# A change to a kernel

A Trainium2 kernel in raw Bass. Each change is traced through the code before it is run; then its result is given, and at the end why.

## The inputs

From the reference program:

~~~python
D_MODEL = 1024
BATCH = 1
SEQ = 1024
DEPTH = 1
MEM_LEN = 256
ROPE_THETA = 10000.0
MAX_POS_OFFSET = 1024
RET_HEADS = 4
RET_DK = 64
RET_DV = 64
RET_CHUNK = 128
RET_W = RET_HEADS * RET_DV
SGU_GROUPS = 4
SGU_DIM = 64
SGU_CHUNK = 128
SGU_W = SGU_GROUPS * SGU_DIM
MLA_HEADS = 8
MLA_Q_RANK = 256
MLA_KV_RANK = 128
MLA_NOPE = 64
MLA_ROPE = 32
MLA_V = 64
MLA_W = MLA_HEADS * MLA_V
ATTN_BLOCK = 128
D_MIX = RET_W + SGU_W + MLA_W
IN_COLS = 4 * RET_W + 2 * SGU_W + MLA_Q_RANK + MLA_KV_RANK + MLA_ROPE
XA_HEADS = 4
XA_DIM = 128
XA_W = XA_HEADS * XA_DIM
N_EXPERTS = 16
N_GROUPS = 4
EXPERTS_PER_GROUP = N_EXPERTS // N_GROUPS
TOP_K = 2
D_EXPERT = 256
DEEPNORM_ALPHA = (2 * DEPTH) ** 0.25
DEEPNORM_BETA = (8 * DEPTH) ** -0.25
LN_EPS = 1e-5
kernel_name = 'hybrid_retention_sgu_mla_moe'
~~~

The reference program's inputs, by name, type and shape:

~~~text
x: float32 [1, 1024, 1024]
mem: float32 [1, 256, 1024]
positions: int32 [1, 1024]
w_in: float32 [1, 1024, 1952]
w_out: float32 [1, 1024, 1024]
sgu_ln_g: float32 [1, 256]
sgu_ln_b: float32 [1, 256]
sgu_w: float32 [1, 4, 128, 128]
sgu_b: float32 [1, 4, 128]
mla_q_norm_g: float32 [1, 256]
mla_w_uq: float32 [1, 256, 768]
mla_kv_norm_g: float32 [1, 128]
mla_w_ukv: float32 [1, 128, 1024]
xa_wq: float32 [1, 1024, 512]
xa_wk: float32 [1, 1024, 512]
xa_wv: float32 [1, 1024, 512]
xa_wo: float32 [1, 512, 1024]
ln_mix_g: float32 [1, 1024]
ln_mix_b: float32 [1, 1024]
ln_xa_g: float32 [1, 1024]
ln_xa_b: float32 [1, 1024]
ln_moe_g: float32 [1, 1024]
ln_moe_b: float32 [1, 1024]
router_w: float32 [1024, 16]
router_bias: float32 [16]
expert_w_gate: float32 [1, 16, 1024, 256]
expert_w_up: float32 [1, 16, 1024, 256]
expert_w_down: float32 [1, 16, 256, 1024]
~~~

## The kernel

This version passes the check below. Parts that the changes do not touch are left out, as marked.

~~~python
import math
import concourse.bass as bass
import numpy as np
from concourse import mybir
f32 = mybir.dt.float32
f32r = mybir.dt.float32r
i32 = mybir.dt.int32
bf16 = mybir.dt.bfloat16
ACT = mybir.ActivationFunctionType
ALU = mybir.AluOpType
AX = mybir.AxisListType
P = 128
# ... lines 13 to 16 left out
RH, RD = 4, 64
# ... lines 18 to 27 left out
CAP = 176
SLOTS = NE * CAP
NOWHERE = 65535
ROW = D + NE + 4
# ... lines 32 to 47 left out
def constants():
# ... lines 49 to 53 left out
    for h in range(RH):
# ... lines 55 to 58 left out
        rows = slice(RD * (h % 2), RD * (h % 2) + RD)
        c[rows, C_QDEC + P * (h // 2):C_QDEC + P * (h // 2) + P] = np.exp(lg[h] * (r + 1))[None, :]
        c[rows, C_ST + h // 2] = np.exp(lg[h] * P)
# ... lines 62 to 69 left out
    def at(name, kib, shape, dt=f32):
        return nc.alloc_sbuf_tensor_at(name, shape, dt, offset=SBUF_BASE + int(kib * 1024))
# ... lines 72 to 74 left out
def project(nc, k):
    at, A = k.at, k.dram
# ... lines 77 to 101 left out
    EARLY, LATE = slice(0, HALF), slice(HALF, S)
# ... lines 103 to 119 left out
    with nc.psum_tensor("unit_ps", [P, 4, 512], f32) as ps, \
# ... lines 121 to 167 left out
        def _(act):
            def split_w(c, s):
# ... lines 170 to 173 left out
                act.activation(whi[:, s, 0:w], wraw[:, s, 0:w], ACT.Copy).then_inc(w_hi_done, 1)
            def split_late(s):
                act.wait_ge(x_late_loaded[s % RAWX], 16 * (s // RAWX + 1))
                act.activation(xhi[:, s, LATE], xraw[:, s % RAWX, LATE], ACT.Copy).then_inc(x_late_hi_done, 1)
            for s in range(KD):
                act.wait_ge(x_loaded[s % RAWX], 16 * (s // RAWX + 1))
                act.activation(xhi[:, s, EARLY], xraw[:, s % RAWX, EARLY], ACT.Copy).then_inc(x_hi_done, 1)
# ... lines 181 to 190 left out
            for u, (c, t) in enumerate(units):
# ... lines 192 to 194 left out
                if c == CH_VG:
                    act.activation(k.rv[:, t, :], ps[:, b, 0:RW], ACT.Copy).then_inc(act_part, 1)
# ... lines 197 to 199 left out
                elif c == CH_UV:
                    act.activation(k.su[:, t, :], ps[:, b, 0:SW], ACT.Copy).then_inc(act_part, 1)
# ... lines 202 to 208 left out
        def _(pe):
            def part(u, s):
# ... lines 211 to 216 left out
                hi, lo = xhi[:, s, t * P:(t + 1) * P], xlo[:, s, t * P:(t + 1) * P]
                o = ps[:, b, 0:w]
                pe.matmul(o, hi, whi[:, s, 0:w], start=(s == 0), stop=False)
                pe.matmul(o, hi, wlo[:, s, 0:w], start=False, stop=False)
                last = pe.matmul(o, lo, whi[:, s, 0:w], start=False, stop=(s == KD - 1))
# ... lines 222 to 234 left out
        def _(dve):
# ... lines 236 to 240 left out
            def split_w(c, s):
# ... lines 242 to 244 left out
                dve.tensor_tensor(wlo[:, s, 0:w], wraw[:, s, 0:w], whi[:, s, 0:w].bitcast(f32), ALU.subtract)\
                   .then_inc(w_lo_done, 1)
            def reduce_angles(s):
# ... lines 248 to 256 left out
                elif s == 3:
                    link(dve.tensor_scalar(turns[:], ang[:], 1.0 / (2 * math.pi), magic, ALU.mult, ALU.add))
                    link(dve.tensor_scalar(turns[:], turns[:], magic, None, ALU.subtract))
# ... lines 260 to 275 left out
            def split_late(s):
                dve.wait_ge(x_late_hi_done, s + 1)
                dve.tensor_tensor(xlo[:, s, LATE], xraw[:, s % RAWX, LATE], xhi[:, s, LATE].bitcast(f32), ALU.subtract)\
                   .then_inc(x_late_lo_done, 1)
            for s in range(KD):
                dve.wait_ge(x_hi_done, s + 1)
                dve.tensor_tensor(xlo[:, s, EARLY], xraw[:, s % RAWX, EARLY], xhi[:, s, EARLY].bitcast(f32), ALU.subtract)\
# ... lines 283 to 291 left out
            for u, (c, t) in enumerate(units):
# ... lines 293 to 302 left out
                if c == CH_QK:
# ... lines 304 to 310 left out
                    dve.tensor_tensor(o4[:, :, 0, :], a4[:, :, 0, :], b4[:, :, 1, :], ALU.subtract)
                    link(dve.tensor_tensor(o4[:, :, 1, :], b4[:, :, 0, :], a4[:, :, 1, :], ALU.add))
                elif c == CH_LAT:
# ... lines 314 to 317 left out
                    dve.tensor_tensor(k.kr[:, t, 0:16], ta[:, 0:16], tb[:, 16:32], ALU.subtract)
# ... lines 319 to 323 left out
                elif c == CH_UV:
# ... lines 325 to 328 left out
                    dve.tensor_scalar(ta[:, 0:SW], ps[:, b, SW:2 * SW], mv[:, 0:1], rs[:, 0:1], ALU.subtract, ALU.mult)\
# ... lines 330 to 357 left out
def prepare(nc, k):
    at, A, cst = k.at, k.dram, k.cst
# ... lines 360 to 374 left out
    on = at("ret_on", 99, [P, RH, RD])
# ... lines 376 to 404 left out
    with nc.psum_tensor("banks2", [P, 8, 512], f32) as ps, \
# ... lines 406 to 415 left out
        def _(pe):
# ... lines 417 to 431 left out
            for t in range(NT):
# ... lines 433 to 444 left out
                for h in (0, 2, 1, 3):
                    r = slice(RD * (h % 2), RD * (h % 2) + RD)
# ... lines 447 to 488 left out
        def _(act):
            def copy_latents(t):
                act.wait_ge(lat_t, t + 1)
                act.activation(lat[:, t % 2, :], ps[:, 0, 0:QR + KVR], ACT.Copy).then_inc(lat_copied, 1)
# ... lines 493 to 495 left out
                act.activation(qkt[:, t % 2, :], ps[:, 1, :], ACT.Copy).then_inc(qk_copied, 1)
            copy_latents(0)
            for t in range(NT):
                tok = slice(t * P, (t + 1) * P)
                act.wait_ge(v_sum, t + 1)
                act.activation(k.v[:, t, :], ps[:, 2, :], ACT.Copy).then_inc(v_copied, 1)
                act.wait_ge(q_sum, t + 1)
                act.activation(qtok[:, t % 2, :, 0:NOPE].rearrange("p (j h) d -> p j h d", j=2),
                               ps[:, 3:5, 0:HD].rearrange("p j (h d) -> p j h d", d=MQ)[:, :, :, 0:NOPE], ACT.Copy)\
# ... lines 505 to 508 left out
                for j in range(2):
                    act.activation(k.kT[0:NOPE, j:MH:2, tok],
                                   ps[NOPE * j:NOPE * (j + 1), 5, :].rearrange("p (h t) -> p h t", t=P), ACT.Copy)\
                       .then_inc(kn_copied, 1)
                act.wait_ge(q_t, t + 1)
                for j in range(2 if t + 1 < NT else 1):
                    act.activation(k.qT[0:MQ, t, 4 * j:4 * j + 4, :],
                                   ps[0:MQ, 3 + j, :].rearrange("p (h t) -> p h t", t=P), ACT.Copy, scale=MLA_SCALE)\
                       .then_inc(qT_copied, 1)
        @block.vector
        def _(dve):
# ... lines 520 to 525 left out
            for t in range(NT):
                b = t % 2
                tok = slice(t * P, (t + 1) * P)
# ... lines 529 to 550 left out
                dve.tensor_tensor(qtok[:, b, :, NOPE:NOPE + 16], ta[:, :, 0:16], tb[:, :, 16:32], ALU.subtract)
# ... lines 552 to 562 left out
                if t + 1 < NT:
                    dve.wait_ge(kv_sum, t + 1)
                    for h in range(RH):
                        r = slice(RD * (h % 2), RD * (h % 2) + RD)
# ... lines 567 to 571 left out
                    for h in range(RH):
                        last = dve.tensor_scalar(on[:, h, :], ps[:, 7, h * RD:(h + 1) * RD], mv4[:, h, 0:1], rs4[:, h:h + 1],
                                                 ALU.subtract, ALU.mult)
# ... lines 575 to 601 left out
def mix_out(nc, k, sps, others, done):
    at, A, cst = k.at, k.dram, k.cst
# ... lines 604 to 630 left out
    class Mix:
# ... lines 632 to 668 left out
        def tensor(pe):
# ... lines 670 to 675 left out
            for t in range(NT):
# ... lines 677 to 685 left out
                for s in range(KD):
                    if t == 0:
                        pe.wait_ge(w_lo, s + 1)
                    hi, lo = mhi[:, t % 2, s, :], mlo[:, t % 2, s, :]
                    for j in range(2):
                        o, c = acc[(t + 1) % 2][:, j, :], slice(512 * j, 512 * j + 512)
                        pe.matmul(o, hi, whi[:, s, c], start=(s == 0), stop=False)
                        pe.matmul(o, hi, wlo[:, s, c], start=False, stop=False)
                        last = pe.matmul(o, lo, whi[:, s, c], start=False, stop=(s == KD - 1))
                last.then_inc(summed, 1)
        @staticmethod
        def split_high(act, s):
# ... lines 698 to 700 left out
            act.activation(whi[:, s, :], wraw[:, s, :], ACT.Copy).then_inc(w_hi, 1)
        @staticmethod
        def scalar(act):
            for t in range(NT):
# ... lines 705 to 709 left out
                act.activation(mhi[:, t % 2].rearrange("p s c -> p (s c)"), tps[:, t % 2].rearrange("p j c -> p (j c)"), ACT.Copy)\
# ... lines 711 to 720 left out
        def split_low(dve, s):
            dve.wait_ge(w_hi, s + 1)
            dve.tensor_tensor(wlo[:, s, :], wraw[:, s, :], whi[:, s, :].bitcast(f32), ALU.subtract).then_inc(w_lo, 1)
        @staticmethod
        def rest(dve, t):
            dve.wait_ge(m_hi, t + 1)
            dve.tensor_tensor(mlo[:, t % 2].rearrange("p s c -> p (s c)"), tps[:, t % 2].rearrange("p j c -> p (j c)"),
                              mhi[:, t % 2].rearrange("p s c -> p (s c)").bitcast(f32), ALU.subtract).then_inc(m_lo, 1)
        @staticmethod
        def vector(dve):
# ... lines 731 to 735 left out
            def norm(t):
                dve.wait_ge(rstd_ready, t + 1)
                link(dve.scalar_tensor_tensor(tmp[:], x1[:, t, 0:D], mv[:, t % 2, 0:1], g[:], ALU.subtract, ALU.mult))
# ... lines 739 to 772 left out
def attend(nc, k):
    at, A, cst = k.at, k.dram, k.cst
# ... lines 775 to 800 left out
        k.sem(n) for n in ("k_hi_made", "q_hi_made", "q_lo_made", "k_lo_made", "k_old_lo_made"))
    on, mv4, rs4, ret_ps = k.ret_last
    nc.clear_and_free_semaphores([s for s in k.used[:older] if s is not k.ret_rstd_ready and s is not k.early_loaded])
    with nc.psum_tensor("s_ps", [P, 2, 2, 512], f32) as sps, \
            nc.psum_tensor("t_ps", [P, 2, 512], f32) as tps, \
            nc.psum_tensor("o_ps", [P, 2, 512], f32) as ops, \
# ... lines 807 to 829 left out
        def _(pe):
            def scores(u):
# ... lines 832 to 841 left out
                for j, (h, a, z) in enumerate(parts(u)):
                    out, keys = sps[:, u % 2, j, 0:(z - a) * P], slice(a * P, z * P)
# ... lines 844 to 899 left out
        def _(act):
            def keys_high(t):
# ... lines 902 to 904 left out
                tok = slice(t * P, (t + 1) * P)
                act.activation(k_hi[0:MQ, :, tok], k.kT[0:MQ, :, tok], ACT.Copy).then_inc(k_hi_made, 1)
            def queries_high(t):
                if t - 2 >= SPLIT:
                    act.wait_ge(scored, units.index((t - 1, 0)))
                act.activation(q_hi[0:MQ, t % 2], k.qT[0:MQ, t], ACT.Copy).then_inc(q_hi_made, 1)
            early = {3: 0, 4: 1, 5: 2, 7: SPLIT}
            for u in range(len(units) + 1):
# ... lines 913 to 928 left out
                if u >= 1:
# ... lines 930 to 934 left out
                    act.activation(probT[:, v % 2, 1, 0:(z - a) * P], tps[:, 1, 0:(z - a) * P], ACT.Copy).then_inc(pT_copied_act, 1)
                if u < KEYS_EARLY:
                    act.wait_ge(keys_sum, u + 1)
                    act.activation(k.xkT[:, u, :], sps[:, 1 - u, 0, 0:MEM], ACT.Copy).then_inc(keys_taken, 1)
# ... lines 939 to 949 left out
        def _(dve):
# ... lines 951 to 961 left out
            def end_retention():
                dve.wait_ge(k.ret_rstd_ready, NT)
                for h in range(RH):
                    last = dve.tensor_scalar(on[:, h, :], ret_ps[:, 7, h * RD:(h + 1) * RD], mv4[:, h, 0:1], rs4[:, h:h + 1],
                                             ALU.subtract, ALU.mult)
# ... lines 967 to 1002 left out
        def _(pool):
            def keys_low(t):
                pool.wait_ge(k_hi_made, t + 1)
                tok = slice(t * P, (t + 1) * P)
                pool.tensor_tensor(k_lo[0:MQ, :, tok], k.kT[0:MQ, :, tok], k_hi[0:MQ, :, tok].bitcast(f32), ALU.subtract)\
                    .then_inc(k_lo_made, 1)
            def queries_low(t):
                pool.wait_ge(q_hi_made, t - SPLIT + 1)
                pool.tensor_tensor(q_lo[0:MQ, t], k.qT[0:MQ, t], q_hi[0:MQ, t % 2].bitcast(f32), ALU.subtract)\
# ... lines 1012 to 1014 left out
            for h in range(0, MH, 2):
                pool.wait_ge(scored, units.index((SPLIT - 1, h)) + 1)
                heads, tok = slice(h, h + 2), slice(0, SPLIT * P)
                pool.tensor_tensor(k_lo[0:MQ, heads, tok], k.kT[0:MQ, heads, tok], k_hi[0:MQ, heads, tok].bitcast(f32), ALU.subtract)\
# ... lines 1019 to 1027 left out
def cross_attend(nc, k):
    at, A, cst = k.at, k.dram, k.cst
# ... lines 1030 to 1080 left out
    in_first = at("in_first_expert", 73, [P, NT, CAP])
    first_ids = at("first_expert_ids", 202.5, [P, CAP])
# ... lines 1083 to 1097 left out
    flat = "p j c -> p (j c)"
    BATCHES = [(0, 4), (4, 6), (6, 8)]
    with nc.psum_tensor("x_tps", [P, 2, 512], f32) as tps, nc.psum_tensor("x_qps", [P, 512], f32) as qps, \
            nc.psum_tensor("x_sps", [P, 2, 512], f32) as sps, nc.psum_tensor("x_ops", [P, 512], f32) as ops, \
            nc.psum_tensor("x_acc", [P, 2, 512], f32) as acc, nc.Block(no_gpsimd_drain=True) as block:
        place_ps = [sps[:, 0, 0:4 * NE], qps[:, 128:128 + 2 * NE], qps[:, 192:192 + 2 * NE]]
        first_ps = [sps[:, 0, 0:2 * CAP], sps[:, 1, 0:2 * CAP], ops[:, 0:2 * CAP], acc[:, 0, 0:2 * CAP]]
        @block.sync
        def _(sp):
            sp.wait_ge(q_lo, KD)
            for s in range(XH):
                sp.dma_start(rawo[:, s, :], A["xa_wo"][s * P:(s + 1) * P, :]).then_inc(o_loaded, 16)
            sp.dma_start(rw[:], A["router_w"].rearrange("(s p) e -> p s e", p=P)).then_inc(rw_loaded, 16)
            sp.dma_start(rb[:], over(A["router_bias"], [P, NE])).then_inc(loaded, 16)
            sp.wait_ge(v_sum, 2)
# ... lines 1113 to 1119 stand in the diff
            for e in range(2):
                sp.dma_start(k.e_gu[:, e], A["w_gu"][e].rearrange("s p n -> p s n")).then_inc(k.gu_loaded[e], 16)
        @block.tensor
        def _(pe):
            def turn(t):
                if t >= 2:
                    pe.wait_ge(pT_taken, t - 1)
                if t >= 4:
                    pe.wait_ge(x2_copied, t - 3)
                if t == NT - 1:
                    pe.wait_ge(mix_normed, 1)
                for j in range(KD):
                    last = pe.transpose(tps[:, j // 4, (j % 4) * P:(j % 4 + 1) * P], x1[:, t, j * P:(j + 1) * P], ident)
                last.then_inc(x_t, 1)
            def queries(t, parts):
# ... lines 1135 to 1198 left out
            def place(n):
                lo, hi = BATCHES[n]
# ... lines 1201 to 1207 left out
                last = pe.matmul(o, tri[:], sel_b[:, lo:hi, :].rearrange("p t e -> p (t e)"), start=True, stop=(hi == 1))
                for t in range(hi - 1):
                    first = max(t + 1, lo)
                    last = pe.matmul(o[:, NE * (first - lo):NE * (hi - lo)], ones[:],
                                     over(sel_b[:, t:t + 1, :], [P, hi - first, NE]), start=False, stop=(t == hi - 2))
                last.then_inc(placed, 1)
            def outputs(t):
# ... lines 1215 to 1220 left out
                for s in range(XH):
                    for j in range(2):
                        o, c = acc[:, j, :], slice(512 * j, 512 * j + 512)
# ... lines 1224 to 1227 left out
            def first_rows(t, chunks):
                pe.wait_ge(first_made, t + 1)
                for s in chunks:
# ... lines 1231 to 1234 left out
                    last = pe.matmul(first_ps[s // 2][:, (s % 2) * CAP:(s % 2 + 1) * CAP], x1[:, t, s * P:(s + 1) * P], in_first[:, t, :],
# ... lines 1236 to 1297 left out
        def _(act):
            def x_high(t):
# ... lines 1300 to 1302 left out
                act.activation(xhi[:].rearrange(flat), tps[:].rearrange(flat), ACT.Copy).then_inc(x_hi, 1)
            def copy_x2(t):
# ... lines 1305 to 1307 left out
                act.activation(x2T[:].rearrange("p s c -> p (s c)"), tps[:].rearrange(flat), ACT.Copy).then_inc(x2_copied, 1)
# ... lines 1309 to 1313 left out
            for s in range(KD):
                act.activation(k.wq_hi[:, s, :], k.wq_raw[:, s, :], ACT.Copy).then_inc(q_hi, 1)
            for t in range(NT + 1):
                if t:
# ... lines 1318 to 1320 left out
                    act.activation(probT[:].rearrange(flat), tps[:].rearrange(flat), ACT.Copy).then_inc(pT_taken, 1)
                if t < NT:
                    act.wait_ge(q_sum, t + 1)
                    act.activation(qtok[:], qps[:], ACT.Copy, scale=XA_SCALE).then_inc(q_taken, 1)
                if t:
# ... lines 1326 to 1328 left out
                    act.activation(ohi[:].rearrange(flat), ops[:], ACT.Copy).then_inc(o_hi, 1)
                if t < NT:
                    act.wait_ge(q_t, t + 1)
                    act.activation(qT[:].rearrange(flat), qps[:], ACT.Copy).then_inc(qT_taken, 1)
# ... lines 1333 to 1345 left out
                if t == 0:
                    for s in range(XH):
                        act.wait_ge(o_loaded, 16 * XH)
                        act.activation(k.xwo_hi[:, s, :], rawo[:, s, :], ACT.Copy).then_inc(w_hi, 1)
# ... lines 1350 to 1352 left out
            for c in range(4):
                act.wait_ge(first_sum, c + 1)
                act.activation(k.xgT[:, 2 * c:2 * c + 2, :], first_ps[c].rearrange("p (s c) -> p s c", c=CAP), ACT.Copy).then_inc(k.xgT_made, 1)
        @block.vector
        def _(dve):
# ... lines 1358 to 1362 left out
            def x_rest(t):
                dve.wait_ge(x_hi, t + 1)
                dve.tensor_tensor(xlo[:].rearrange(flat), tps[:].rearrange(flat), xhi[:].rearrange(flat).bitcast(f32), ALU.subtract)\
# ... lines 1366 to 1374 left out
            def norm(t):
# ... lines 1376 to 1378 left out
                link(dve.scalar_tensor_tensor(tmp[:], x1[:, t, 0:D], mv[:, t % 2, 0:1], g[:], ALU.subtract, ALU.mult))
# ... lines 1380 to 1390 left out
            def rank_experts(n):
                lo, hi = BATCHES[n]
                t = slice(lo, hi)
                dve.wait_ge(neg_done, hi)
                link(dve.tensor_scalar(neg_exp[:, t, :], neg_exp[:, t, :], 1.0, None, ALU.add))
                link(dve.reciprocal(score[:, t, :], neg_exp[:, t, :]))
                link(dve.tensor_tensor(bia[:, t, :], score[:, t, :], over(rb[:, None, :], [P, hi - lo, NE]), ALU.add))
# ... lines 1398 to 1400 left out
                rank_of(r, beats[:, :, NG * lo:NG * hi, :], v)
# ... lines 1402 to 1404 left out
            def choose(n):
                lo, hi = BATCHES[n]
                t = slice(lo, hi)
                rank_of(best[:, t, :], gbeats[:, :, t, :], gsum[:, t, :])
                link(dve.tensor_scalar(best[:, t, :], best[:, t, :], 1.0, None, ALU.is_lt))
                link(dve.tensor_tensor(sel[:, t, :].rearrange("p t (g e) -> p (t g) e", e=EG), rank[:, t].rearrange("p t g e -> p (t g) e"),
                                       over(best[:, t, :].rearrange("p t g -> p (t g)")[:, :, None], [P, NG * (hi - lo), EG]), ALU.mult))
# ... lines 1412 to 1416 left out
                dve.tensor_tensor(x1[:, t, D:D + NE].rearrange("p t (e g) -> p t g e", g=NG), gate[:, t, :].rearrange("p t (g e) -> p t g e", e=EG),
                                  over(den[:, t][:, :, None, None], [P, hi - lo, NG, EG]), ALU.mult).then_inc(weights_made, 1)
            def number(n):
                lo, hi = BATCHES[n]
                t = slice(lo, hi)
                dve.wait_ge(placed, n + 1)
                at_row = place_ps[n].rearrange("p (t e) -> p t e", e=NE)
                dve.scalar_tensor_tensor(fits[:, t, :], at_row, float(CAP) + 0.5, sel[:, t, :], ALU.is_lt, ALU.mult)
                link(dve.tensor_tensor(val[:, t, :], at_row, over(base[:].rearrange("p g e -> p (g e)")[:, None, :], [P, hi - lo, NE]), ALU.add))
# ... lines 1426 to 1428 left out
                for u in range(lo, hi):
# ... lines 1430 to 1432 left out
                link(dve.tensor_tensor(code[:, t, 1], code[:, t, 1], code[:, t, 0], ALU.subtract))
# ... lines 1434 to 1449 left out
            for s in range(KD):
                dve.wait_ge(q_hi, s + 1)
                dve.tensor_tensor(k.wq_lo[:, s, :], k.wq_raw[:, s, :], k.wq_hi[:, s, :].bitcast(f32), ALU.subtract).then_inc(q_lo, 1)
            dve.wait_ge(mix_rstd, 1)
            link(dve.scalar_tensor_tensor(tmp[:], last, mix_mv[:, 0:1], mix_g[:], ALU.subtract, ALU.mult))
# ... lines 1455 to 1457 left out
            for t in range(NT + 1):
                if t:
                    dve.wait_ge(o_hi, t)
                    dve.tensor_tensor(olo[:].rearrange(flat), ops[:], ohi[:].rearrange(flat).bitcast(f32), ALU.subtract)\
# ... lines 1462 to 1477 left out
                if t == 0:
# ... lines 1479 to 1481 left out
                    for s in range(XH):
                        dve.wait_ge(w_hi, s + 1)
                        dve.tensor_tensor(k.xwo_lo[:, s, :], rawo[:, s, :], k.xwo_hi[:, s, :].bitcast(f32), ALU.subtract).then_inc(w_lo, 1)
# ... lines 1485 to 1498 left out
            link(dve.tensor_tensor(over_cap[:], sel[:], fits[:], ALU.subtract))
# ... lines 1500 to 1507 left out
        def _(pool):
# ... lines 1509 to 1513 left out
            def scatter(n, tiles):
# ... lines 1515 to 1519 left out
                for t in tiles:
                    pool.wait_ge(x2_made, t + 1)
                    for j in range(2):
                        pool.indirect_dma_start(k.xs_dram, bass.IndirectOffsetOnAxis(ap=k.slot[:, t, j:j + 1], axis=0), x1[:, t, :], None,
# ... lines 1524 to 1527 left out
            pool.iota(base[:], [[CAP, NG], [NG * CAP, EG]], base=0, channel_multiplier=0, **imprecise).then_inc(consts_made, 1)
            pool.iota(x1[:, :, R_LOW + 1], [[P, NT]], base=-NOWHERE, channel_multiplier=1, **imprecise).then_inc(consts_made, 1)
            pool.memset(x1[:, :, R_LOW + 2:ROW], 0.0).then_inc(consts_made, 1)
            pool.iota(first_ids[:], [[1, CAP]], base=1, channel_multiplier=0, **imprecise).then_inc(consts_made, 1)
# ... lines 1532 to 1538 left out
                pool.wait_ge(var_ready, t + 1)
                link(pool.tensor_scalar(mv[:, t % 2, 1:2], mv[:, t % 2, 1:2], EPS, None, ALU.add))
                pool.tensor_tensor(rs[:, t % 2:t % 2 + 1], mv[:, t % 2, 1:2], half[:], ALU.pow).then_inc(rstd_ready, 1)
            scatter(0, [1, 2, 3])
            scatter(1, [4, 5])
            scatter(2, [6, 7])
def experts(nc, k):
    at, A, cst = k.at, k.dram, k.cst
    B1 = CAP - P
    ROWS = (P, B1)
    dn_hi = at("e_dn_hi", 12, [P, 2, 4, 512], f32r)
    dn_lo = at("e_dn_lo", 28, [P, 2, 4, 512], f32r)
    rows = [at(f"x_rows{b}", 44 + 8.25 * b, [P, 2, ROW]) for b in range(2)]
    z = [at(f"z{c}", 60.5 + 4 * c, [ROWS[c], D]) for c in range(2)]
    tmp = [at(f"ln3_tmp{c}", 68.5 + 4 * c, [ROWS[c], D]) for c in range(2)]
# ... lines 1554 to 1565 stand in the diff
    wgt = at("slot_weight", 149.5, [P, 2, 2])
    ids = at("slot_ids", 149.53125, [P, 2, 2, 2], i32)
    zsum = at("z_sums", 149.5625, [P, 2, 2])
    nmean = at("z_neg_mean", 149.59375, [P, 2])
    sq = at("z_squares", 149.625, [P, 2])
    rs = at("z_rstd", 149.65625, [P, 2])
    half = at("minus_half", 149.6875, [P, 2])
    share = at("minus_share", 149.71875, [P, 1])
    ident = cst[:, C_ID:C_ID + P]
    gu_loaded, dn_loaded = k.gu_loaded, k.dn_loaded
    rows_loaded = [k.sem("rows_loaded_even"), k.sem("rows_loaded_odd")]
    consts_made, weight_read, ids_read = k.sem("consts7"), k.sem("weight_read"), k.sem("ids_read")
    stats_cleared = k.sem("stats_cleared")
    fields_cleared, high_known, placed_at = k.sem("fields_cleared"), k.sem("high_known"), k.sem("placed_at")
    rows_t, x_done = k.sem("rows_t"), k.sem("xT_done")
    dn_hi_done, dn_lo_done = k.sem("dn_hi_done"), k.sem("dn_lo_done")
    gsum, silu, hmul, hhi_done, hlo_done = k.sem("gu_sum"), k.sem("silu_done"), k.sem("h_mul"), k.sem("hhi_done"), k.sem("hlo_done")
    ysum, z_made, z_stored, held, held_sp = (k.sem(x) for x in ("y_sum", "z_made", "z_stored", "held", "held_sp"))
    low_gathered = [k.sem("low_gathered_even"), k.sem("low_gathered_odd")]
    mean_made, squared, var_made, rstd_made = k.sem("z_mean_made"), k.sem("z_squared"), k.sem("z_var_made"), k.sem("z_rstd_made")
    centred, out_made, out_scattered = k.sem("z_centred"), k.sem("out_made"), k.sem("out_scattered")
# ... lines 1587 to 1593 stand in the diff
        for e in range(NG):
            alone(e)
        with eng.Fori(NG // 2, NE // 2 - 1) as i:
            for b in range(2):
                step(lambda a, c: i * (2 * a) + (b * a + c), lambda a, c: i * a + c, lambda a, c: i * (2 * a) + ((b - NG) * a + c), i * 2 + b, b)
        for e in (NE - 2, NE - 1):
            alone(e)
    def lowest(e):
        return isinstance(e, int) and e < NG
    def is_one_of_last(e, count):
        return isinstance(e, int) and e >= NE - count
    with nc.psum_tensor("rowsT_ps", [P, 3, 512], f32) as tps, nc.psum_tensor("h_ps", [P, 2, 512], f32) as hps, \
            nc.psum_tensor("y_ps", [P, 3, 512], f32) as yps, nc.Block(no_gpsimd_drain=True) as block:
        @block.sync
        def _(sp):
            k.any_over["sp"] = sp.value_load(k.over_flag[0:1, 0:1], min_val=0, max_val=2 * S)
            def hold(sem, value):
                sp.wait_ge(sem, value)
                sp.sem_inc(held_sp, 1)
            def fetch(row, b):
                for c in range(2):
                    sp.dma_start(rows[b][0:ROWS[c], c, :], k.xs_dram[bass.ds(row + c * P, ROWS[c]), :]).then_inc(rows_loaded[b], 16)
            sp.wait_ge(k.rows_scattered, 16 * 2 * NT)
# ... lines 1617 to 1627 stand in the diff
                hold(z_stored, n(32, 128))
                for c in range(2):
# ... lines 1630 to 1635 stand in the diff
        @block.gpsimd
        def _(pool):
            k.any_over["pool"] = pool.value_load(k.over_flag[0:1, 0:1], min_val=0, max_val=2 * S)
            def hold(sem, value):
                pool.wait_ge(sem, value)
                pool.sem_inc(held, 1)
            pool.sem_inc(z_stored, 128)
            pool.sem_inc(out_free, 2)
            pool.sem_inc(rstd_made, 1)
            imprecise = dict(allow_small_or_imprecise_dtypes=True)
            pool.iota(slot_id[:], [[CAP, NE], [P, 2]], base=0, channel_multiplier=1, **imprecise).then_inc(consts_made, 1)
            pool.memset(half[:], -0.5).then_inc(consts_made, 1)
            pool.wait_ge(consts_made, 2)
            def read_fields(col, n, b):
                pool.tensor_copy(wgt[:, b, :], rows[b][:, :, bass.ds(col, 1)].rearrange("p c w -> p (c w)")).then_inc(weight_read, 1)
                hold(placed_at, n)
                pool.tensor_scalar(ids[:, b], where[:], float(NOWHERE), None, ALU.add).then_inc(ids_read, 1)
                hold(ids_read, n)
            def gather_low(b):
                for c in range(2):
                    pool.indirect_dma_start(rows[b][0:ROWS[c], c, 0:D], None, k.z_dram, bass.IndirectOffsetOnAxis(ap=ids[0:ROWS[c], b, c, 0:1], axis=0),
# ... lines 1657 to 1659 left out
            def step(n, h, g_, e, b):
                last = is_one_of_last(e, 1)
                if not last:
                    hold(z_made, n(4, 4))
                    hold(rows_t, n(1, 2))
                    read_fields(n(1, D + 1), n(1, 2), 1 - b)
                    if not (isinstance(e, int) and lowest(e + 1)):
                        hold(z_stored, n(32, 64))
# ... lines 1668 to 1673 left out
                hold(squared, g_(2, 2))
                pool.tensor_scalar(sq[:], sq[:], 1.0 / D, EPS / ALPHA ** 2, ALU.mult, ALU.add).then_inc(var_made, 1)
                hold(var_made, g_(1, 1))
                hold(out_made, g_(2, 2))
                pool.tensor_tensor(rs[:], sq[:], half[:], ALU.pow).then_inc(rstd_made, 1)
                for c in range(2):
                    hold(out_made, g_(2, c + 3))
                    pool.indirect_dma_start(A["out"], bass.IndirectOffsetOnAxis(ap=ids[0:ROWS[c], b, c, 1:2], axis=0), o[c][:], None,
                                            bounds_check=S - 1, oob_is_err=False).then_inc(out_scattered, 16)
                if not is_one_of_last(e, 2):
                    hold(out_scattered, g_(32, 32))
                    pool.sem_inc(out_free, 1)
            def finish_last(g_):
                hold(out_made, g_(2, 2))
                for c in range(2):
                    r = slice(0, ROWS[c])
                    hold(squared, g_(2, c + 1))
                    pool.tensor_scalar(sq[r, c:c + 1], sq[r, c:c + 1], 1.0 / D, EPS / ALPHA ** 2, ALU.mult, ALU.add).then_inc(last_var_made, 1)
                    hold(last_var_made, c + 1)
                    pool.tensor_tensor(rs[r, c:c + 1], sq[r, c:c + 1], half[r, c:c + 1], ALU.pow).then_inc(last_rstd_made, 1)
                for c in range(2):
                    hold(out_made, g_(2, c + 3))
                    pool.indirect_dma_start(A["out"], bass.IndirectOffsetOnAxis(ap=ids[0:ROWS[c], (NE - 1) % 2, c, 1:2], axis=0), tmp[c][:], None,
# ... lines 1697 to 1701 left out
        def _(pe):
            def turn(b, n):
                pe.wait_ge(rows_loaded[b], n)
                for s in range(KD):
                    pe.transpose(tps[:, s // 4, (s % 4) * P:(s % 4 + 1) * P], rows[b][:, 0, s * P:(s + 1) * P], ident)
                for s in range(KD):
                    last = pe.transpose(tps[:, 2, s * B1:(s + 1) * B1], rows[b][0:B1, 1, s * P:(s + 1) * P], ident[0:B1, 0:B1])
                last.then_inc(rows_t, 1)
            pe.wait_ge(k.xgT_made, 4)
            pe.sem_inc(rows_t, 1)
            pe.sem_inc(x_done, 1)
            def step(n, h, g_, e, b):
                last = is_one_of_last(e, 1)
                pe.wait_ge(x_done, n(1, 1))
                pe.wait_ge(gu_loaded[b], h(16, 16))
                for m in range(2):
                    pe.wait_ge(hmul, n(2, m + 1))
                    for gu in range(2):
                        w = slice(gu * DE + m * P, gu * DE + (m + 1) * P)
                        for s in range(KD):
                            end = pe.matmul(hps[:, m, gu * CAP:(gu + 1) * CAP], gate_up[:, b, s, w], xT[:, s, :], start=(s == 0), stop=(s == KD - 1))
                    end.then_inc(gsum, 1)
                if last:
# ... lines 1725 to 1749 stand in the diff
            k.any_over["act"] = act.value_load(k.over_flag[0:1, 0:1], min_val=0, max_val=2 * S)
            def rows_over():
                for j in range(2):
                    act.activation(xT[:, 4 * j:4 * j + 4, 0:P], tps[:, j, :].rearrange("p (s c) -> p s c", c=P), ACT.Copy)
# ... lines 1754 to 1763 stand in the diff
                for m in range(2):
                    act.wait_ge(gsum, n(2, m + 1))
                    act.wait_ge(hmul, n(2, m + 1))
# ... lines 1767 to 1778 stand in the diff
                    return
                for c in range(2):
                    act.wait_ge(mean_made, g_(2, c + 1))
                    act.wait_ge(rstd_made, g_(1, 1))
                    act.activation(junk[0:ROWS[c], :], z[c][:], ACT.Square, bias=nmean[0:ROWS[c], c:c + 1], accum_out=sq[0:ROWS[c], c:c + 1]).then_inc(squared, 1)
                    act.wait_ge(squared, g_(2, c + 1))
            steps(act, step)
        @block.vector
        def _(dve):
            k.any_over["dve"] = dve.value_load(k.over_flag[0:1, 0:1], min_val=0, max_val=2 * S)
# ... lines 1789 to 1795 stand in the diff
            def place(n, b):
                dve.wait_ge(high_known, n)
                dve.tensor_tensor(where[:], rows[b][:, :, R_LOW:R_LOW + 2], over(is_high[:, b, :, None], [P, 2, 2]), ALU.mult).then_inc(placed_at, 1)
            def put_out(n, blocks=range(2)):
                dve.wait_ge(rstd_made, n(1, 1))
                dve.wait_ge(out_free, n(1, 1))
                for c in blocks:
                    r = slice(0, ROWS[c])
                    dve.scalar_tensor_tensor(o[c][:], tmp[c][:], rs[r, c:c + 1], b_[r, :], ALU.mult, ALU.add).then_inc(out_made, 1)
            def mean(c, n):
                r = slice(0, ROWS[c])
                dve.wait_ge(z_made, n(4, 2 * c + 6))
                dve.scalar_tensor_tensor(nmean[r, c:c + 1], zsum[r, c, 0:1], zsum[r, c, 1:2], share[r, :], ALU.add, ALU.mult).then_inc(mean_made, 1)
            def centre(c, g_):
                r = slice(0, ROWS[c])
                dve.wait_ge(mean_made, g_(2, c + 1))
                dve.wait_ge(out_made, g_(2, c + 1))
                dve.scalar_tensor_tensor(tmp[c][:], z[c][:], nmean[r, c:c + 1], g[r, :], ALU.add, ALU.mult).then_inc(centred, 1)
            for b in range(2):
                dve.memset(rows[b][:, 1, D:ROW], 0.0).then_inc(fields_cleared, 1)
            dve.sem_inc(hmul, 2)
            dve.sem_inc(z_made, 4)
            dve.memset(sq[:], float(D)).then_inc(stats_cleared, 1)
            dve.memset(zsum[:], 0.0).then_inc(stats_cleared, 1)
            dve.memset(share[:], -1.0 / D).then_inc(stats_cleared, 1)
            dve.memset(rs[:], 1.0).then_inc(stats_cleared, 1)
            for c in range(2):
                dve.memset(tmp[c][:], 0.0).then_inc(stats_cleared, 1)
            dve.wait_ge(stats_cleared, 6)
            split_down(0, lambda a, c: c)
            dve.wait_ge(k.gains_loaded, 32)
            def step(n, h, g_, e, b):
                last = is_one_of_last(e, 1)
                for m in range(2):
# ... lines 1830 to 1836 stand in the diff
                    put_out(g_)
                if not last:
                    dve.wait_ge(rows_t, n(1, 2))
                    know_high(n(1, 1), 1 - b)
                    dve.wait_ge(ids_read, n(1, 1))
                    place(n(1, 2), 1 - b)
                dve.wait_ge(weight_read, n(1, 1))
                if not lowest(e):
                    dve.wait_ge(low_gathered[b], h(32, 32 - 16 * NG))
                dve.wait_ge(z_stored, n(32, 128))
# ... lines 1847 to 1853 stand in the diff
                    if last and u == 2:
                        centre(0, g_)
                if last:
                    mean(1, n)
                    centre(1, g_)
                    for c in range(2):
                        r = slice(0, ROWS[c])
                        dve.wait_ge(centred, g_(2, c + 1))
                        dve.wait_ge(last_rstd_made, c + 1)
                        dve.scalar_tensor_tensor(tmp[c][:], tmp[c][:], rs[r, c:c + 1], b_[r, :], ALU.mult, ALU.add).then_inc(out_made, 1)
                    return
                if not lowest(e):
                    for c in range(2):
                        mean(c, n)
                    for c in range(2):
# ... lines 1869 to 1878 left out
def overflow(nc, k):
    at, A, cst = k.at, k.dram, k.cst
# ... lines 1881 to 1886 left out
    wgt = at("ov_weight", 74, [P, 1])
# ... lines 1888 to 1907 left out
    with nc.psum_tensor("ovT_ps", [P, 2, 512], f32) as tps, nc.psum_tensor("ov_h_ps", [P, 512], f32) as hps, \
            nc.psum_tensor("ov_y_ps", [P, 2, 512], f32) as yps, nc.Block(no_gpsimd_drain=True) as block:
        @block.sync
        def _(sp):
            with sp.If(k.any_over["sp"] > 0):
                def expert(e):
                    sp.wait_ge(w_used, e + 1)
                    sp.dma_start(gu[:], A["w_gu"][bass.ds(e, 1)].rearrange("a s p n -> p (a s) n")).then_inc(w_loaded, 16)
                    sp.dma_start(dn[:], A["w_dn"][bass.ds(e, 1)].rearrange("a s p n -> p (a s) n")).then_inc(w_loaded, 16)
# ... lines 1917 to 1925 left out
        def _(pool):
            with pool.If(k.any_over["pool"] > 0):
                pool.memset(half[:], -0.5).then_inc(half_made, 1)
                pool.wait_ge(turned, NT)
                for t in range(NT):
                    pool.indirect_dma_start(x2[:, t, 0:D], None, k.z_dram, bass.IndirectOffsetOnAxis(ap=k.slot[:, t, 0:1], axis=0),
# ... lines 1932 to 1937 left out
        def _(pe):
            with pe.If(k.any_over["pe"] > 0):
# ... lines 1940 to 1945 left out
                def tile(n, e, t):
# ... lines 1947 to 1954 left out
                    for j in range(2):
                        for f in range(2):
                            last = pe.matmul(yps[:, j, :], hid[:, f, :], dn[:, 2 * f + j, :], start=(f == 0), stop=(f == 1))
# ... lines 1958 to 1964 left out
        def _(act):
            with act.If(k.any_over["act"] > 0):
                def tile(n, e, t):
# ... lines 1968 to 1972 left out
                    act.activation(ysb[:], yps[:].rearrange("p j c -> p (j c)"), ACT.Copy, scale=wgt[:]).then_inc(y_out, 1)
                over_all(act, lambda e: None, tile)
        @block.vector
        def _(dve):
            with dve.If(k.any_over["dve"] > 0):
# ... lines 1978 to 1982 left out
                def tile(n, e, t):
                    dve.wait_ge(y_out, n + 1)
                    dve.tensor_copy(xs[:], xT[:, bass.ds(t, 1)].rearrange("p t s c -> p (t s) c")).then_inc(staged, 1)
                    dve.tensor_copy(wgt[:], k.comb_over[:, bass.ds(t, 1), bass.ds(e, 1)].rearrange("p t e -> p (t e)")).then_inc(weighted, 1)
# ... lines 1987 to 1990 left out
                    x = x2[:, bass.ds(t, 1), 0:D].rearrange("p t c -> p (t c)")
# ... lines 1992 to 1997 left out
                for t in range(NT):
# ... lines 1999 to 2006 left out
                    dve.scalar_tensor_tensor(tmp[:], x, mv[:, 0:1], g[:], ALU.subtract, ALU.mult).then_inc(chain, 1)
# ... lines 2008 to 2012 left out
def program(nc, A, upto=99):
    k = Shared()
    k.dram = A
    k.at = at = placer(nc)
    k.sem = nc.alloc_semaphore
# ... lines 2018 to 2042 left out
    k.mem_loaded = k.sem("mem_loaded")
    k.wq_hi, k.wq_lo = at("wq_hi", 105, [P, KD, XW], f32r), at("wq_lo", 121, [P, KD, XW], f32r)
    k.xwo_hi, k.xwo_lo = at("xwo_hi", 137, [P, XH, D], f32r), at("xwo_lo", 153, [P, XH, D], f32r)
    k.wq_raw, k.wq_loaded = at("wq_raw", 89, [P, KD, XW]), k.sem("wq_loaded")
    k.memT = at("memT", 62, [P, KD, MEM])
    k.xkT, k.xv = at("xkT", 6, [P, XH, MEM]), at("xv", 16, [P, 2, XW])
    k.mem_early = at("mem_early", 60, [P, KD, MEM])
    k.wk_early = [at(f"xa_wk_early{h}", (68, 52)[h], [P, KD, XD]) for h in range(KEYS_EARLY)]
    k.early_loaded = k.sem("early_loaded")
    k.xs_dram = nc.dram_tensor("slot_rows", [SLOTS, ROW], f32).ap()
    k.z_dram = nc.dram_tensor("slot_sums", [SLOTS, D], f32).ap()
    k.rows_scattered, k.rows_zeroed = k.sem("rows_scattered"), k.sem("rows_zeroed")
    k.slot = at("slots", 11, [P, NT, 2], i32)
    k.any_over = {}
    k.over_flag = at("over_flag", 11.0625, [1, 1], i32)
    k.comb_over = at("combine_over", 11.125, [P, NT, NE])
# ... lines 2059 to 2065 stand in the diff
    used = []
    for i, f in enumerate(phases[:upto]):
        def sem(name):
            used.append(nc.alloc_semaphore(name))
            return used[-1]
        k.sem, k.used = sem, used
        f(nc, k)
    return k
def layouts(x, mem, positions, w_in, w_out, sgu_ln_g, sgu_ln_b, sgu_w, sgu_b,
            mla_q_norm_g, mla_w_uq, mla_kv_norm_g, mla_w_ukv,
            xa_wq, xa_wk, xa_wv, xa_wo,
            ln_mix_g, ln_mix_b, ln_xa_g, ln_xa_b, ln_moe_g, ln_moe_b,
            router_w, router_bias, expert_w_gate, expert_w_up, expert_w_down):
    c = np.ascontiguousarray
    a = {}
    a["cst"] = constants()
# ... lines 2082 to 2099 left out
    a["w_dn"] = c(expert_w_down[0][RUN].reshape(NE, 2, P, 2, D // 2).transpose(0, 1, 3, 2, 4).reshape(NE, 4, P, D // 2))
# ... lines 2101 to 2112 left out
~~~

## The check

Each version is built for the chip and then run in the instruction-level simulator with its race detector on. The run must end, and the outputs must be finite and agree with the reference within bounds. A version can fail by a data race, a semaphore race, a deadlock, NaN or inf, wrong values, a read of memory that it has not written, or a refusal by the build. The simulator fills memory that was never written with NaN and refuses most reads of bytes that still belong to an earlier tile.

## Change 1, to the kernel above

~~~diff
--- before.py
+++ after.py
@@ -1113,7 +1113,7 @@
             sp.dma_start(g[:], over(A["ln_xa_g"], [P, D])).then_inc(loaded, 16)
             sp.dma_start(b[:], over(A["ln_xa_b"], [P, D])).then_inc(loaded, 16)
             sp.wait_ge(w_lo, XH)
-            sp.dma_start(k.e_dn[:], A["w_dn"][0].rearrange("s p n -> p s n")).then_inc(k.dn_loaded, 16)
+            sp.dma_start(k.e_dn[:], A["w_dn"][0].rearrange("s p n -> p s n")).then_inc(k.dn_loaded[0], 16)
             sp.dma_start(k.g3[:], over(A["ln_moe_g"], [P, D])).then_inc(k.gains_loaded, 16)
             sp.dma_start(k.b3[:], over(A["ln_moe_b"], [P, D])).then_inc(k.gains_loaded, 16)
             sp.wait_ge(q_sum, NT)
@@ -1554,12 +1554,13 @@
     o = [at(f"ln3_out{c}", 76.5 + 4 * c, [ROWS[c], D]) for c in range(2)]
     junk = at("ln3_junk", 84.5, [P, D])
     g, b_ = k.g3, k.b3
-    gate_up, dn_raw = k.e_gu, k.e_dn
+    gate_up, dn_raw = k.e_gu, [k.e_dn, at("e_down_raw_odd", 150, [P, 4, 512])]
+    SMALL = slice(P, CAP)
     xT = k.xgT
     hh = at("h", 143, [P, 2, CAP])
     act_g = at("silu_g", 144.5, [P, 2, CAP])
-    hhi = at("h_hi", 146, [P, 2, CAP], f32r)
-    hlo = at("h_lo", 147.5, [P, 2, CAP], f32r)
+    hhi = at("h_hi", 146, [P, 2, P], f32r)
+    hlo = at("h_lo", 147.5, [P, 2, P], f32r)
     slot_id = at("slot_number", 149, [P, NE, 2])
     is_high = at("slot_is_high", 149.25, [P, 2, 2])
     where = at("slot_where", 149.28125, [P, 2, 2])
@@ -1587,7 +1588,8 @@
     out_free = k.sem("out_free")
     last_var_made, last_rstd_made = k.sem("last_var_made"), k.sem("last_rstd_made")
     UNITS = [(0, 0), (0, 1), (1, 0), (1, 1)]
-    BANK = [0, 1, 2, 0]
+    BANK = [0, 1, 2, 2]
+    FROM = [0, 0, 0, 64]
     def steps(eng, step):
         def alone(e):
             step(lambda a, c: e * a + c, lambda a, c: e // 2 * a + c, lambda a, c: (e - NG) * a + c, e, e % 2)
@@ -1617,11 +1619,8 @@
             sp.wait_ge(fields_cleared, 2)
             for e in range(2):
                 fetch(e * CAP, e)
+            sp.dma_start(dn_raw[1][:], A["w_dn"][1].rearrange("s p n -> p s n")).then_inc(dn_loaded[1], 16)
             def step(n, h, g_, e, b):
-                last = is_one_of_last(e, 1)
-                if not last:
-                    hold(dn_lo_done, n(4, 4))
-                    sp.dma_start(dn_raw[:], A["w_dn"][bass.ds(n(1, 1), 1)].rearrange("a s p n -> p (a s) n")).then_inc(dn_loaded, 16)
                 if not is_one_of_last(e, 2):
                     hold(gsum, n(2, 2))
                     sp.dma_start(gate_up[:, b], A["w_gu"][bass.ds(n(1, 2), 1)].rearrange("a s p n -> p (a s) n")).then_inc(gu_loaded[b], 16)
@@ -1630,6 +1629,8 @@
                     hold(z_made, n(4, 2 * c + 6))
                     sp.dma_start(k.z_dram[bass.ds(n(CAP, c * P), ROWS[c]), :], z[c][:]).then_inc(z_stored, 16)
                 if not is_one_of_last(e, 2):
+                    hold(ysum, n(4, 12))
+                    sp.dma_start(dn_raw[b][:], A["w_dn"][bass.ds(n(1, 2), 1)].rearrange("a s p n -> p (a s) n")).then_inc(dn_loaded[b], 16)
                     hold(placed_at, n(1, 1))
                     fetch(n(CAP, 2 * CAP), b)
             steps(sp, step)
@@ -1725,25 +1726,26 @@
                     k.any_over["pe"] = pe.value_load(k.over_flag[0:1, 0:1], min_val=0, max_val=2 * S)
                 else:
                     turn(1 - b, h(32, 32 * (1 + b)))
-                def down(u, f):
-                    c, j = UNITS[u]
+                def down(j, f):
                     w = 2 * f + j
-                    hi, lo = (t[:, f, c * P:c * P + ROWS[c]] for t in (hhi, hlo))
-                    out = yps[0:ROWS[c], BANK[u], :]
+                    hi, lo, out = hhi[:, f, :], hlo[:, f, :], yps[:, j, :]
                     pe.matmul(out, hi, dn_hi[:, b, w, :], start=(f == 0), stop=False)
                     pe.matmul(out, hi, dn_lo[:, b, w, :], start=False, stop=False)
                     return pe.matmul(out, lo, dn_hi[:, b, w, :], start=False, stop=(f == 1))
                 pe.wait_ge(dn_lo_done, n(4, 4))
                 pe.wait_ge(hlo_done, n(2, 1))
-                for u, free in ((0, 4), (1, 2), (2, 3)):
-                    pe.wait_ge(z_made, n(4, free))
-                    down(u, 0)
+                for j in range(2):
+                    pe.wait_ge(z_made, n(4, j + 1))
+                    down(j, 0)
                 pe.wait_ge(hlo_done, n(2, 2))
-                for u in range(3):
-                    down(u, 1).then_inc(ysum, 1)
-                pe.wait_ge(z_made, n(4, 5))
-                down(3, 0)
-                down(3, 1).then_inc(ysum, 1)
+                for j in range(2):
+                    down(j, 1).then_inc(ysum, 1)
+                pe.wait_ge(z_made, n(4, 4))
+                for f in range(2):
+                    for u in (2, 3):
+                        j = UNITS[u][1]
+                        end = pe.matmul(yps[FROM[u]:FROM[u] + B1, BANK[u], :], hh[:, f, SMALL], dn_raw[b][:, 2 * f + j, :], start=(f == 0), stop=(f == 1))
+                end.then_inc(ysum, 2)
             steps(pe, step)
         @block.scalar
         def _(act):
@@ -1754,10 +1756,10 @@
                 act.activation(xT[:, :, P:CAP], tps[:, 2, 0:KD * B1].rearrange("p (s c) -> p s c", c=B1), ACT.Copy).then_inc(x_done, 1)
             def split_down(b):
                 for s in range(4):
-                    act.activation(dn_hi[:, b, s, :], dn_raw[:, s, :], ACT.Copy).then_inc(dn_hi_done, 1)
+                    act.activation(dn_hi[:, b, s, :], dn_raw[b][:, s, :], ACT.Copy).then_inc(dn_hi_done, 1)
             act.sem_inc(ysum, 8)
             act.wait_ge(stats_cleared, 6)
-            act.wait_ge(dn_loaded, 16)
+            act.wait_ge(dn_loaded[0], 16)
             split_down(0)
             def step(n, h, g_, e, b):
                 last = is_one_of_last(e, 1)
@@ -1767,12 +1769,12 @@
                     act.activation(act_g[:, m, :], hps[:, m, 0:CAP], ACT.Silu).then_inc(silu, 1)
                     act.wait_ge(hmul, n(2, m + 3))
                     act.wait_ge(ysum, n(4, 8))
-                    act.activation(hhi[:, m, :], hh[:, m, :], ACT.Copy).then_inc(hhi_done, 1)
+                    act.activation(hhi[:, m, :], hh[:, m, 0:P], ACT.Copy).then_inc(hhi_done, 1)
                 if not last:
                     act.wait_ge(rows_t, n(1, 2))
                     act.wait_ge(gsum, n(2, 2))
                     rows_over()
-                    act.wait_ge(dn_loaded, n(16, 32))
+                    act.wait_ge(dn_loaded[1 - b], h(16, 16 * (1 + b)))
                     act.wait_ge(ysum, n(4, 8))
                     split_down(1 - b)
                 if lowest(e):
@@ -1789,7 +1791,7 @@
             def split_down(b, n):
                 for s in range(4):
                     dve.wait_ge(dn_hi_done, n(4, s + 1))
-                    dve.tensor_tensor(dn_lo[:, b, s, :], dn_raw[:, s, :], dn_hi[:, b, s, :].bitcast(f32), ALU.subtract).then_inc(dn_lo_done, 1)
+                    dve.tensor_tensor(dn_lo[:, b, s, :], dn_raw[b][:, s, :], dn_hi[:, b, s, :].bitcast(f32), ALU.subtract).then_inc(dn_lo_done, 1)
             def know_high(e, b):
                 dve.tensor_tensor(is_high[:, b, :], rows[b][:, :, R_HIGH], slot_id[:, bass.ds(e, 1), :].rearrange("p a c -> p (a c)"), ALU.is_equal)\
                    .then_inc(high_known, 1)
@@ -1830,7 +1832,7 @@
                     dve.wait_ge(silu, n(2, m + 1))
                     dve.tensor_tensor(hh[:, m, :], act_g[:, m, :], hps[:, m, CAP:2 * CAP], ALU.mult).then_inc(hmul, 1)
                     dve.wait_ge(hhi_done, n(2, m + 1))
-                    dve.tensor_tensor(hlo[:, m, :], hh[:, m, :], hhi[:, m, :].bitcast(f32), ALU.subtract).then_inc(hlo_done, 1)
+                    dve.tensor_tensor(hlo[:, m, :], hh[:, m, 0:P], hhi[:, m, :].bitcast(f32), ALU.subtract).then_inc(hlo_done, 1)
                     if last:
                         put_out(g_, [m])
                 if not lowest(e) and not last:
@@ -1847,7 +1849,7 @@
                 for u, (c, j) in enumerate(UNITS):
                     r, f = slice(0, ROWS[c]), slice(512 * j, 512 * j + 512)
                     dve.wait_ge(ysum, n(4, u + 9))
-                    dve.scalar_tensor_tensor(z[c][:, f], yps[r, BANK[u], :], wgt[r, b, c:c + 1], rows[b][r, c, f], ALU.mult, ALU.add,
+                    dve.scalar_tensor_tensor(z[c][:, f], yps[FROM[u]:FROM[u] + ROWS[c], BANK[u], :], wgt[r, b, c:c + 1], rows[b][r, c, f], ALU.mult, ALU.add,
                                              accum_out=zsum[r, c, j:j + 1]).then_inc(z_made, 1)
                     if last and u == 1:
                         mean(0, n)
@@ -2059,7 +2061,7 @@
     k.xgT, k.xgT_made = at("xgT", 137, [P, KD, CAP]), k.sem("first_xgT_made")
     k.e_gu = at("e_gate_up", 105, [P, 2, KD, 512])
     k.e_dn = at("e_down_raw", 89, [P, 4, 512])
-    k.gu_loaded, k.dn_loaded = [k.sem("gate_up_loaded_even"), k.sem("gate_up_loaded_odd")], k.sem("down_loaded")
+    k.gu_loaded, k.dn_loaded = [k.sem("gate_up_loaded_even"), k.sem("gate_up_loaded_odd")], [k.sem("down_loaded_even"), k.sem("down_loaded_odd")]
     k.g3, k.b3 = at("ln3_g", 97, [P, D]), at("ln3_b", 101, [P, D])
     k.gains_loaded = k.sem("ln3_gains_loaded")
     phases = [project, prepare, attend, cross_attend, experts, overflow]
~~~

### Trace

1. Hunks, in order.
 - Cross block, SP: the load of `k.e_dn` increments `dn_loaded[0]`.
 - Expert buffers: `dn_raw` becomes two tensors, the odd one at 150 KiB; `SMALL` is 128:176; `hhi` and `hlo` shrink to `[P, 2, P]`.
 - `BANK` is `[0, 1, 2, 2]`; `FROM` is `[0, 0, 0, 64]`.
 - SP: adds the prelude load of expert 1; drops the load behind `dn_lo_done`; adds the load of expert e+2 behind `ysum, n(4, 12)`.
 - PE: the large block keeps three products per `(j, f)` in banks 0 and 1. The small block becomes fp32 products of `hh` and `dn_raw` into bank 2 at partitions 0 and 64, with one increment of 2.
 - ACT and DVE: `split_down` indexes `dn_raw[b]`; ACT waits on `dn_loaded[1 - b]`; `hhi`/`hlo` take 128 columns; the z loop reads from `FROM[u]`.
 - `program`: two `dn_loaded` semaphores.

2. Space. `[P, 4, 512]` fp32 is 8192 B per partition, so the odd buffer covers 150 to 158 KiB. The highest small tensor shown below it, `share`, starts at 149.71875 and holds 4 B. `h_hi` at 146 and `h_lo` at 147.5 now take 1 KiB each, inside their former room. Could an earlier tensor still be live at 150 to 158? `k.xwo_hi` covers 137 to 153 and `k.xwo_lo` 153 to 169. SP's prelude waits `k.rows_scattered, 16 * 2 * NT`; each scatter follows `x2_made, t + 1`, and each tile's x2 follows the output product that reads `xwo`. Any tensor live throughout the cross block, such as `x1` or `cst`, cannot share those bytes with `xwo`. Overflow's own tensors belong to a later block. The left-out addresses cannot be checked further.

3. Down-load counts, with h(a, c) = e//2·a + c.
 - e=0, b=0: ACT waits `dn_loaded[1]` ≥ 16, which is the prelude load of expert 1.
 - e=1, b=1: `dn_loaded[0]` ≥ 0+32. The cross block gave 16, and SP's step 0 load of expert 2 gives 32.
 - e=2: `dn_loaded[1]` ≥ 16+16, from SP step 1, expert 3.
 - e=8, i=4: `dn_loaded[1]` ≥ 64+16 = 80. That is five loads, experts 1, 3, 5, 7 and 9.
 - e=14: `dn_loaded[1]` ≥ 112+16 = 128. That is eight loads, the last being expert 15, issued in step 13. Step 13 is not among the last two, so it does load.
 Two loads on one semaphore are never in flight together: the second waits for `ysum` of the expert that consumed the first.

4. Can SP overwrite `dn_raw[b]` under a reader? The readers are ACT, DVE and now PE. PE's `pe.wait_ge(dn_lo_done, n(4, 4))` follows DVE's four subtractions, and each of those follows `dn_hi_done`. PE's small products come later, and SP holds `ysum` ≥ 4e+12. With the initial 8, that is reached only by the final increment of 2 in step e. The matmuls complete in program order, as the Trainium skill's TensorE page states, so the earlier product u=2 is covered too. First use by PE is also ordered: DMA, ACT's `dn_loaded` wait, `dn_hi_done`, DVE, `dn_lo_done`, PE.

5. Does SP's new wait make a cycle? In step e its z stores hold `z_made` up to 4e+8 when they run, which already needs `ysum` 4e+12. ACT's wait for expert e+1 stands in step e and is served by SP step e−1. SP step e−1 needs the end of products and z of e−1. DVE produces that z after `weight_read` and `low_gathered` of its own step, and none of those printed waits asks for ACT's split of e+1. SP then continues to `placed_at, n(1, 1)`, a wait that stood there before. No cycle appears in the printed lines.

6. `ysum` trace. It starts at 8. At e=0, j=0 and j=1 give 9 and 10; the last matmul gives 12. DVE waits 9, 10, 11, 12. The value 11 is skipped, but `wait_ge` 11 is met by 12, when both small products are finished. At e=1 the base is 12 and the end 16. ACT's `n(4, 8)` equals the end of the previous step. At e=15 the base is 68 and the end 72, DVE's u=3 threshold. PE's first increment follows ACT's `sem_inc(ysum, 8)` through `split_down(0)` and `dn_lo_done`. Is an increment of 2 on a matmul legal? The skill speaks of steps of 1 for compute semaphores; the code adds 8 and 128 only through `sem_inc`. No printed line shows a refusal, so this stays as residual risk.

7. PSUM reuse. `z_made` starts at 4. PE waits 4e+1 for bank 0 and 4e+2 for bank 1, which are the previous step's u=0 and u=1 reads. Bank 2 waits 4e+4, covering both u=2 and u=3. At e=0 all are met by 4. At e=15 the waits are 61, 62 and 64; step 14's reads end at 64. While DVE reads banks 0 and 1, PE writes bank 2. DVE reads bank 2 only after the end increment, so nothing collides there.

8. Two groups are open together in bank 2: order f=0 u=2, f=0 u=3, f=1 u=2, f=1 u=3. Does the second `start` clear the first's bits? u=2 writes partitions 0 to 47, quadrants 0 and 1. u=3 writes 64 to 111, quadrants 2 and 3. The PSUM page says the zero region is bank × written quadrants and that groups in different quadrants are independent, so both accumulate. Banks 0 and 1 hold one group each.

9. Operand legality. The stationary operand is `[128, 48]`, the moving one `[128, 512]`, both fp32, and the output is one 2 KiB bank at partition 0 or 64, both permitted column positions. Weight index `2 * f + j` takes j from `UNITS`: (1,0), (1,1). On DVE, in0 is PSUM 64:112, while `wgt[0:48]` and `rows[0:48]` start together at 0. There is only one PSUM tensor input and the SBUF inputs share a quadrant. The output `z[1]` has 48 rows, matching.

10. `hh` is now read by PE at `SMALL`. It is written before `hlo_done` 2e+2: hmul, then ACT's `hhi_done`, then DVE's subtraction. DVE rewrites `hh` in step e+1 after waiting `ysum` 4e+12 at u=3 of step e, so the read is over. `hhi` is rewritten only after ACT's `ysum, n(4, 8)`, and `hlo` after the resulting `hhi_done`. Removing the split for the small rows leaves fp32 products, with no value lost. All 176 columns are still covered, 128 and 48.

11. Weighing. No printed line leaves a race, gap or cycle. The riskiest new access is SP's refill of `dn_raw[b]` while PE reads it directly, closed by `hold(ysum, n(4, 12))`. The residue is the increment of 2 and the unprinted addresses. The forecast is that the version will pass.

Verdict before the run: it passes the check (chance of passing: 85 in 100).

### Result

The version passed the check. It also gave the right result on a Trainium2 chip.

## Why change 1 passed

A near version failed with a semaphore race:

~~~text
SemaphoreRace: SP (I-7430) increments semaphore 112:down_loaded from 16 to 32 and is not ordered after Activation (I-8585)'s wait for it >= 16, which can be met by SP (I-5555) (incremented it to 16) and also by this update: on hardware the wait may pass after either.
~~~

From that version to this one:

~~~diff
--- before.py
+++ after.py
@@ -1114,5 +1114,5 @@
             sp.dma_start(b[:], over(A["ln_xa_b"], [P, D])).then_inc(loaded, 16)
             sp.wait_ge(w_lo, XH)
-            sp.dma_start(k.e_dn[:], A["w_dn"][0].rearrange("s p n -> p s n")).then_inc(k.dn_loaded, 16)
+            sp.dma_start(k.e_dn[:], A["w_dn"][0].rearrange("s p n -> p s n")).then_inc(k.dn_loaded[0], 16)
             sp.dma_start(k.g3[:], over(A["ln_moe_g"], [P, D])).then_inc(k.gains_loaded, 16)
             sp.dma_start(k.b3[:], over(A["ln_moe_b"], [P, D])).then_inc(k.gains_loaded, 16)
@@ -1620,5 +1620,5 @@
             for e in range(2):
                 fetch(e * CAP, e)
-            sp.dma_start(dn_raw[1][:], A["w_dn"][1].rearrange("s p n -> p s n")).then_inc(dn_loaded, 16)
+            sp.dma_start(dn_raw[1][:], A["w_dn"][1].rearrange("s p n -> p s n")).then_inc(dn_loaded[1], 16)
             def step(n, h, g_, e, b):
                 if not is_one_of_last(e, 2):
@@ -1631,5 +1631,5 @@
                 if not is_one_of_last(e, 2):
                     hold(ysum, n(4, 12))
-                    sp.dma_start(dn_raw[b][:], A["w_dn"][bass.ds(n(1, 2), 1)].rearrange("a s p n -> p (a s) n")).then_inc(dn_loaded, 16)
+                    sp.dma_start(dn_raw[b][:], A["w_dn"][bass.ds(n(1, 2), 1)].rearrange("a s p n -> p (a s) n")).then_inc(dn_loaded[b], 16)
                     hold(placed_at, n(1, 1))
                     fetch(n(CAP, 2 * CAP), b)
@@ -1760,5 +1760,5 @@
             act.sem_inc(ysum, 8)
             act.wait_ge(stats_cleared, 6)
-            act.wait_ge(dn_loaded, 16)
+            act.wait_ge(dn_loaded[0], 16)
             split_down(0)
             def step(n, h, g_, e, b):
@@ -1775,5 +1775,5 @@
                     act.wait_ge(gsum, n(2, 2))
                     rows_over()
-                    act.wait_ge(dn_loaded, n(16, 32))
+                    act.wait_ge(dn_loaded[1 - b], h(16, 16 * (1 + b)))
                     act.wait_ge(ysum, n(4, 8))
                     split_down(1 - b)
@@ -2062,5 +2062,5 @@
     k.e_gu = at("e_gate_up", 105, [P, 2, KD, 512])
     k.e_dn = at("e_down_raw", 89, [P, 4, 512])
-    k.gu_loaded, k.dn_loaded = [k.sem("gate_up_loaded_even"), k.sem("gate_up_loaded_odd")], k.sem("down_loaded")
+    k.gu_loaded, k.dn_loaded = [k.sem("gate_up_loaded_even"), k.sem("gate_up_loaded_odd")], [k.sem("down_loaded_even"), k.sem("down_loaded_odd")]
     k.g3, k.b3 = at("ln3_g", 97, [P, D]), at("ln3_b", 101, [P, D])
     k.gains_loaded = k.sem("ln3_gains_loaded")
~~~

The weak place is that two down-projection loads can now be in flight together. The cross block loads `k.e_dn` for expert 0. SP's prelude then loads `dn_raw[1]`, and no printed wait for the first load stands between them. ACT's `act.wait_ge(dn_loaded[0], 16)` must mean that expert 0 has landed.

The rule comes from the message and the DMA page. A wait must not be reachable by the increments of a load that is ordered neither after it nor after the increments that it counts, and two DMAs in flight that share a semaphore can fill each other's count.

In the near version both loads incremented `dn_loaded`. The message names SP's I-7430, raising `down_loaded` from 16 to 32, likely the prelude load. It is not ordered after Activation's I-8585 wait for 16, likely the one before `split_down(0)`. I-5555 is likely the cross-block load.

Here the prelude increments `dn_loaded[1]`, so only the expert 0 load can meet the first wait. The next increment of `dn_loaded[0]` is expert 2's, issued after `hold(ysum, n(4, 12))`. That value needs PE's products, which follow ACT's split and its wait. `h(16, 16 * (1 + b))` gives 16 at e=0 and 32 at e=1, which is 16 for each load on that parity's semaphore up to expert e+1.

The trace in hindsight. The forecast was right. Step 3 decided it: it counted each parity's loads and noted "Two loads on one semaphore are never in flight together", which is the property that the near version lacked. The recount agrees: 80 at e=8, 128 at e=14.

Step 2 rested on left-out addresses and on an order of each tile's x2 after the output product that the printed lines do not show. Step 5 closed on printed lines only. Step 6 left open the increment of 2 on a matmul; the pass and the correct chip run settle that it builds and runs. The last step called the refill of `dn_raw[b]` the riskiest access, while the near failure lay in the sharing of the load semaphore.

To carry over. When a change turns one load buffer into two so that loads can overlap, check for each wait on the load semaphore that every later load that raises it is ordered after that wait or after the increments that the wait counts; a semaphore per buffer, with the refill held behind the consumer, gives that.
